# A change to a kernel

A Trainium2 kernel in raw Bass. Each change is traced through the code before it is run; then its result is given, and at the end why.

## The inputs

From the reference program:

~~~python
D_MODEL = 1024
BATCH = 1
SEQ = 1024
DEPTH = 2
DEC_BATCH = 1
DEC_SEQ = 64
PAST_LEN = 2048
CHUNK = 64
N_EVEN = (DEPTH + 1) // 2
N_ODD = DEPTH // 2
PLE_DIM = 256
D_A = D_MODEL // 2
CONV_W = 3
H_F = 8
HD_F = 64
D_F = H_F * HD_F
D_MIX = D_A + D_F
IN_COLS = 3 * D_A + 3 * D_F + H_F
IN_SPLITS = (D_A, 2 * D_A, 3 * D_A, 3 * D_A + D_F, 3 * D_A + 2 * D_F, 3 * D_A + 3 * D_F)
QBLK = 128
HD_R = 64
H_R = D_MODEL // HD_R
LORA_W = 64
LORA_A = 64
LORA_G = 128
D_FF = -(-8 * D_MODEL // (3 * 256)) * 256
NORM_EPS = 1e-6
GN_EPS = 64e-5
L2_EPS = 1e-12
NEG_INF = -1e30
RWKV_NAMES = ('r_mu', 'r_w_r', 'r_w_k', 'r_w_v', 'r_w_o', 'r_w0', 'r_w1', 'r_w2', 'r_a0', 'r_a1', 'r_a2',
              'r_g1', 'r_g2', 'r_k_k', 'r_k_a', 'r_r_k', 'r_ln_w', 'r_ln_b')
kernel_name = 'hybrid_conv_fox_rwkv7_stream_step'
~~~

The reference program's inputs, by name, type and shape:

~~~text
x_prompt: float32 [1, 1024, 1024]
x_sample: float32 [1, 64, 1024]
p_prompt: float32 [2, 1, 1024, 256]
p_sample: float32 [2, 1, 64, 256]
cache_k: float32 [1, 1, 2048, 8, 64]
cache_v: float32 [1, 1, 2048, 8, 64]
cache_logf: float32 [1, 1, 2048, 8]
state_conv: float32 [1, 1, 2, 512]
state_shift: float32 [1, 1, 1024]
state_wkv: float32 [1, 1, 16, 64, 64]
mix_norm_pre: float32 [2, 1024]
mix_norm_post: float32 [2, 1024]
ffn_norm_pre: float32 [2, 1024]
ffn_norm_post: float32 [2, 1024]
e_w_in: float32 [1, 1024, 3080]
e_b_f: float32 [1, 8]
e_conv_w: float32 [1, 3, 512]
e_w_out: float32 [1, 1024, 1024]
r_mu: float32 [1, 6, 1024]
r_w_r: float32 [1, 1024, 1024]
r_w_k: float32 [1, 1024, 1024]
r_w_v: float32 [1, 1024, 1024]
r_w_o: float32 [1, 1024, 1024]
r_w0: float32 [1, 1024]
r_w1: float32 [1, 1024, 64]
r_w2: float32 [1, 64, 1024]
r_a0: float32 [1, 1024]
r_a1: float32 [1, 1024, 64]
r_a2: float32 [1, 64, 1024]
r_g1: float32 [1, 1024, 128]
r_g2: float32 [1, 128, 1024]
r_k_k: float32 [1, 1024]
r_k_a: float32 [1, 1024]
r_r_k: float32 [1, 16, 64]
r_ln_w: float32 [1, 1024]
r_ln_b: float32 [1, 1024]
f_w_gate: float32 [2, 1024, 2816]
f_w_up: float32 [2, 1024, 2816]
f_w_down: float32 [2, 2816, 1024]
ple_norm: float32 [2, 1024]
ple_gate: float32 [2, 1024, 1024]
ple_proj: float32 [2, 256, 1024]
~~~

## The kernel

This version passes the check below. Parts that the changes do not touch are left out, as marked.

~~~python
from contextlib import ExitStack, contextmanager
import numpy as np
import concourse.bass as bass
from concourse import mybir
F32 = mybir.dt.float32
F32R = mybir.dt.float32r
BF16 = mybir.dt.bfloat16
U8 = mybir.dt.uint8
ALU = mybir.AluOpType
ACT = mybir.ActivationFunctionType
AX_X = mybir.AxisListType.X
P = 128
D = 1024
KT = D // P
SEQ, DEC, PAST = 1024, 64, 2048
PAD = 2
P0 = PAD
S0 = PAD + SEQ + PAD
T = S0 + DEC
# ... lines 20 to 27 left out
HALF = NF // 2
PLE = 256
NP_ = PLE // P
HR = 16
NPAIR = HR // 2
C = 64
NCHUNK = SEQ // C
# ... lines 35 to 39 left out
SLOTS = 4
SLOT = HALF * P
WCOLS = KT * P
# ... lines 43 to 53 left out
MIXER = 2 * NF + 4 * KT + 2 * KT
CHUNKS = [3 * 8 + 5, 3 * 8 + 5 + MIXER + 6 + 4 * KT]
NORMED = [2 * KT, 7 * KT]
VEC = ["pre0", "pre1", "post0", "post1", "fpre0", "fpre1", "fpost0", "fpost1", "ple0", "ple1",
       "mu0", "mu1", "mu2", "mu3", "mu4", "mu5", "w0", "a0", "kk", "ka", "rk", "lnw", "lnb", "shift"]
V = {n: i for i, n in enumerate(VEC)}
NV = len(VEC)
# ... lines 61 to 65 left out
class Tally:
    def __init__(self, engine):
        self.engine, self.n, self.per, self.i = engine, {}, {}, None
    def val(self, name, off=0):
        base = self.n.get(name, 0) + off
        if self.per.get(name):
            return self.i * self.per[name] + base
        return base
    def some(self, name, off=0):
        return bool(self.per.get(name)) or self.n.get(name, 0) + off > 0
    def up(self, name, k=1):
        self.n[name] = self.n.get(name, 0) + k
        return self.val(name)
    @contextmanager
    def loop(self, times, **per):
        before = dict(self.n)
        with self.engine.Fori(0, times) as i:
            self.i, self.per = i, per
            yield i
        for name in self.n.keys() | per.keys():
            moved = self.n.get(name, 0) - before.get(name, 0)
            assert moved == per.get(name, 0), (self.engine, name, moved, per.get(name, 0))
            self.n[name] = self.n.get(name, 0) + moved * (times - 1)
        self.i, self.per = None, {}
    def unit(self):
        s = self.n.get("mm_done", 0) % 2
        return s, self.up("mm_done"), self.up(f"read{s}")
# ... lines 93 to 95 left out
    def chunk(self):
        slot = self.n.get("chunk", 0) % SLOTS
        self.up("chunk")
        return slot, self.up(f"w{slot}", 16)
    def skip_chunks(self, chunks):
        for _ in range(chunks):
            self.chunk()
def build_trunk(nc, I, O, stop=99):
    ctx = ExitStack()
    with ctx:
        def sb(name, shape, dt=F32):
            return ctx.enter_context(nc.sbuf_tensor(name, shape, dt))
        def sem(name):
            return ctx.enter_context(nc.semaphore(name))
        def scratch(name, shape):
            return nc.dram_tensor(name, shape, F32, kind="Internal").ap()
        with ExitStack() as rounded:
            Hr, Ar, Br, Wr, TMr, DWr = (rounded.enter_context(nc.sbuf_tensor(n, shape, F32R)) for n, shape in (
                ("H_r", [P, KT, T]), ("A_r", [P, KT, T]), ("B_r", [P, NF, T]), ("W_r", [P, SLOTS, WCOLS]),
                ("TM_r", [P, 4, T]), ("DW_r", [P, 2, DOWN[0] * P])))
        H = sb("H", [P, KT, T])
        A = sb("A", [P, KT, T])
        B = sb("B", [P, NF, T])
        W = sb("W", [P, SLOTS, WCOLS])
        TM = sb("TM", [P, 4, T])
        sb("DW", [P, 2, DOWN[0] * P])
        cst = sb("cst", [P, NCST])
        vec = sb("vec", [P, NV, KT])
# ... lines 124 to 134 left out
        ps = ctx.enter_context(nc.psum_tensor("ps", [P, 8, 512], F32))
        Af = A[:, :, :].rearrange("p a n -> p (a n)")
        Bf = B[:, :, :].rearrange("p a n -> p (a n)")
        Tf = TM[:, :, :].rearrange("p a n -> p (a n)")
        Brf = Br[:, :, :].rearrange("p a n -> p (a n)")
# ... lines 140 to 146 stand in the diff
            return UPPER[t.stage][m % 2]
        def enter(t, stage):
            t.stage, t.n["wh"] = stage, 0
        WV = KT * DA
        wv, wvl, wvh = Bf[:, 8 * T:8 * T + WV], Brf[:, 8 * T:8 * T + WV], Brf[:, 12 * T:12 * T + WV]
        Hf = H[:, :, :].rearrange("p a n -> p (a n)")
        BIAS = [Af[:, SEQ * h:SEQ * h + SEQ] for h in range(HF)]
        TOP = [[Af[:, HF * SEQ + 16 * b + 8 * h:HF * SEQ + 16 * b + 8 * h + 8] for h in range(2)] for b in range(2)]
        QN = Af[:, HF * SEQ + 32:HF * SEQ + 32 + NA * P].rearrange("p (a n) -> p a n", a=NA)
        EXP = [Tf[:, SEQ * j:SEQ * j + SEQ].rearrange("p (h n) -> p h n", h=2) for j in range(3)]
        EXPS = [Tf[:, SEQ * j:SEQ * j + 512].rearrange("p (a h n) -> p a h n", a=4, h=2) for j in range(3)]
        CKT = Tf[:, 3200:3200 + 8 * (8 + NBLK)].rearrange("p (k h) -> p k h", h=HF)
        zcol = Tf[:, 3500:3501]
        MB = [Hf[:, SEQ * f:SEQ * f + SEQ].rearrange("p (h n) -> p h n", h=2) for f in range(2)]
        MBS = [Hf[:, 512 * b:512 * b + P] for b in range(2)]
        cumk = Hf[0:HF, 2 * SEQ:2 * SEQ + NALL]
# ... lines 163 to 211 left out
        def v1(name, kt):
            return vec[:, V[name], kt:kt + 1]
        def c3(ap):
            return ap.rearrange("p (c n) -> p c n", c=NCH)
        def pset(s):
            return ps[:, NCH * s:NCH * s + NCH, 0:CH]
        d_cum = scratch("d_cum", [HF, SEQ])
        d_cums = scratch("d_cums", [HF, NALL])
        d_x = {n: scratch(f"d_{n}", [NPAIR, P, T]) for n in
               ("w", "a", "g", "r", "k", "sum")}
        d_h = scratch("d_h", [P, KT, T])
        d_y = scratch("d_y", [P, KT, T])
        d_bk = scratch("d_bk", [NPAIR, P, (NCHUNK + 1) * P])
        d_ar = scratch("d_ar", [NPAIR, P, (NCHUNK + 1) * P])
        d_v = scratch("d_v", [NPAIR, P, (NCHUNK + 1) * C])
        names = ["setup", "held", "x_in", "mm_done", "read0", "read1", "w_used", "wl_ready", "xh_ready", "xl_ready", "h_out", "h_in", "sq_ready", "sq_used", "rs_ready",
                 "normed", "h_ready", "pe_step", "act_step", "dve_step", "pool_step", "out_done",
# ... lines 229 to 235 stand in the diff
                 "y_out0", "y_out1", "y_in", "y_used", "mid_ready", "mid_hi", "mid_split", "o_all", "l_in", "l_out", "dve_p", "act_p", "pool_p", "gn_ready"]
        S = {n: sem(n) for n in names}
        for j in range(SLOTS):
            S[f"w{j}"] = sem(f"w{j}")
        block = ctx.enter_context(nc.Block())
        @block.sync
        def _(sp):
            t = Tally(sp)
            def chunk(src, n, rows=P):
                w = t.n.get("chunk", 0)
                slot = w % SLOTS
                t.up("chunk")
                if t.some("chunk", -3):
                    sp.wait_ge(S["w_used"], t.val("chunk", -3))
                sp.dma_start(W[0:rows, slot, 0:n], src).then_inc(S[f"w{slot}"], 16)
            for dst, src in ((cst[:, :], I["cst"]), (vec[:, :, :], I["vecs"]), (convw[:, :, :], I["convw"]),
                             (convs[:, :, :], I["convs"]), (bf[:, :], I["bf"]), (TM[:, 3, 0:len(LEVELS) * C], I["lvl"])):
                sp.dma_start(dst, src).then_inc(S["setup"], 16)
            for j in range(KT):
                sp.dma_start(H[:, j, :], I["x"][:, j, :]).then_inc(S["x_in"], 16)
# ... lines 256 to 264 left out
            def channel_mixer(l):
                for half in range(2):
# ... lines 267 to 271 left out
                    with t.loop(KT // 2, chunk=4) as i:
                        for j in range(2):
                            w2 = I["wdown"][l, bass.ds(i * 4 + (2 * j + half), 1)].rearrange("a p n -> (a p) n")
# ... lines 275 to 300 left out
        def _(pe):
# ... lines 302 to 304 left out
            def unit(chunks, xs, cols=P, rows=P, ws=None):
                s, mm, rd = t.unit()
                pe.wait_ge(S[f"read{s}"], t.val(f"read{s}", -1))
                n, total = 0, sum(chunks)
                for count in chunks:
                    w = t.n.get("chunk", 0)
                    slot = w % SLOTS
                    t.up("chunk")
                    t.up("w_used")
                    pe.wait_ge(S[f"w{slot}"], t.up(f"w{slot}", 16))
                    for j in range(count):
                        for c in range(NCH):
                            ins = nc.tensor.matmul(
                                ps[0:cols, NCH * s + c, 0:CH], W[0:rows, slot, j * cols:(j + 1) * cols],
                                xs[n][0:rows, c * CH:(c + 1) * CH], start=(n == 0), stop=(n == total - 1))
                            if j == 0 and c == 0:
                                first_use(ins)
                        n += 1
                ins.then_inc(S["mm_done"], 1)
            def split_unit(xh, xl, cols=P, arriving=False, chunks=(KT,), mids=False):
                s, mm, rd = t.unit()
                pe.wait_ge(S[f"read{s}"], t.val(f"read{s}", -1))
                k0, total = 0, sum(chunks)
                for count in chunks:
                    slot, _ = t.chunk()
                    t.up("w_used")
                    pe.wait_ge(S["wl_ready"], t.up("wl_ready"))
                    wh, wl = wh_of(t), Wr[:, slot, 0:KT * P]
                    for j in range(count):
                        k1 = k0 + j
                        if arriving:
                            pe.wait_ge(S["xl_ready"], t.up("xl_ready"))
                        if mids:
                            pe.wait_ge(S["mid_split"], t.up("mid_split"))
                        for n, (w, x) in enumerate(((wh, xh), (wh, xl), (wl, xh))):
                            for c in range(NCH):
                                ins = nc.tensor.matmul(ps[0:cols, NCH * s + c, 0:CH], w[:, j * cols:(j + 1) * cols],
                                                       x[k1][:, c * CH:(c + 1) * CH],
                                                       start=(k1 == 0 and n == 0), stop=(k1 == total - 1 and n == 2))
                                if j == 0 and n == 0 and c == 0:
                                    first_use(ins)
                    k0 += count
                ins.then_inc(S["mm_done"], 1)
# ... lines 348 to 373 left out
            xl, xh = ([x[:, j, :] for j in range(KT)] for x in (Ar, Hr))
            def split_units(count, xh, xl):
                for j in range(4):
                    split_unit(xh, xl, arriving=(j == 0))
                with t.loop(count // 4 - 1, chunk=4, w_used=4, wl_ready=4, wh=4, mm_done=4, read0=2, read1=2,
                            w0=16, w1=16, w2=16, w3=16):
                    for j in range(4):
                        split_unit(xh, xl)
            def dense8(count):
                with t.loop(count // 4, chunk=4, w_used=4, mm_done=4, read0=2, read1=2, w0=16, w1=16, w2=16, w3=16):
                    for j in range(4):
                        unit([KT], xs)
# ... lines 386 to 550 left out
            def channel_mixer():
# ... lines 552 to 556 left out
                xl, xh = ([x[:, j, :] for j in range(KT)] for x in (Ar, Hr))
                for half in range(2):
# ... lines 559 to 561 left out
                    with t.loop(HALF // 2, chunk=4, w_used=4, wl_ready=4, wh=4, mm_done=4, read0=2, read1=2,
                                w0=16, w1=16, w2=16, w3=16):
# ... lines 564 to 569 left out
                    with t.loop(KT // 2 - 1, chunk=4, w_used=4, wl_ready=4, wh=4, mm_done=2, read0=1, read1=1,
                                w0=16, w1=16, w2=16, w3=16):
# ... lines 572 to 578 left out
                xh = [Br[:, NP_ + j, :] for j in range(KT)]
# ... lines 580 to 584 left out
                with t.loop(KT // 2 - 1, chunk=4, w_used=4, wl_ready=2, wh=2, mm_done=4, read0=2, read1=2,
                            w0=16, w1=16, w2=16, w3=16):
# ... lines 587 to 594 left out
            X = [[B[:, 8 * b + j, :] for j in range(KT)] for b in range(2)]
            def lora(b, first, rows, out):
                pe.wait_ge(S["xn_ready"], t.up("xn_ready", KT))
                unit([KT], X[b], cols=rows)
# ... lines 599 to 601 left out
                slot = w % SLOTS
                t.up("chunk")
                t.up("w_used")
                pe.wait_ge(S[f"w{slot}"], t.up(f"w{slot}", 16))
                for m in range(KT):
                    s, mm, rd = t.unit()
                    pe.wait_ge(S[f"read{s}"], t.val(f"read{s}", -1))
                    for c in range(NCH):
                        ins = nc.tensor.matmul(ps[:, NCH * s + c, 0:CH], W[0:rows, slot, m * P:(m + 1) * P],
                                               out[0:rows, c * CH:(c + 1) * CH], start=True, stop=True)
                        if m == 0 and c == 0:
                            first_use(ins)
                    ins.then_inc(S["mm_done"], 1)
# ... lines 615 to 631 stand in the diff
                pe.wait_ge(S[f"read{s}"], t.val(f"read{s}"))
            def heads(g):
                return [(4 * g + a, a, h, slice(C * h, C * h + C)) for a in range(4) for h in range(2)]
            def await_(name, n=1):
                pe.wait_ge(S[name], t.up(name, n))
                pe.sem_inc(S["held"], 1)
            def gram(c, g):
# ... lines 639 to 643 left out
                pe.sem_inc(S["held"], 1)
# ... lines 645 to 650 left out
            def turn_n(c, g):
# ... lines 652 to 654 left out
                pe.sem_inc(S["held"], 1)
# ... lines 656 to 661 left out
            def token_major(c, g):
                pe.wait_ge(S["tok_read"], t.val("tok_read"))
                pe.wait_ge(S["g_ready"], t.val("g_done"))
                pe.sem_inc(S["held"], 1)
# ... lines 666 to 694 left out
                pe.sem_inc(S["held"], 1)
# ... lines 696 to 713 left out
                pe.sem_inc(S["held"], 1)
# ... lines 715 to 729 left out
            def chunk(c, prepare=True):
                n = c + 1
                y(n, 0, 0)
                turn_n(n, 1)
                from_state(c, 0)
                y(n, 0, 1)
                z(0, 0)
                from_state(c, 1)
                z(0, 1)
                y(n, 1, 0)
                solve(c, 0)
                y(n, 1, 1)
                z(1, 0)
                solve(c, 1)
                token_major(n, 0)
                z(1, 1)
                y(n, 2, 0)
                outputs(c, 0)
                y(n, 2, 1)
                z(2, 0)
                to_state(c, 0)
                token_major(n, 1)
                z(2, 1)
                y(n, 3, 0)
                outputs(c, 1)
                y(n, 3, 1)
                z(3, 0)
                if prepare:
                    gram(c + 2, 0)
                z(3, 1)
                y(n, 4, 0)
                to_state(c, 1)
                y(n, 4, 1)
                z(4, 0)
                if prepare:
                    gram(c + 2, 1)
                z(4, 1)
                if prepare:
                    turn_n(c + 2, 0)
# ... lines 769 to 819 left out
        def _(act):
# ... lines 821 to 948 left out
            def channel_mixer(l):
# ... lines 950 to 954 left out
                def mid_tiles(i, j, at, first=False):
# ... lines 956 to 959 left out
                    nc.scalar.activation(c3(TM[:, j, :]), pset(s), ACT.Silu).then_inc(S[f"read{s}"], 1)
# ... lines 961 to 963 left out
                    nc.scalar.activation(hi, TM[:, j, :], ACT.Copy).then_inc(S["mid_hi"], 1)
                    t.up("mid_hi")
                for half in range(2):
# ... lines 967 to 973 left out
                    if half == 0:
                        for j in range(KT):
# ... lines 976 to 981 left out
                            nc.scalar.activation(c3(TM[:, j % 2, :]), pset(s), ACT.Copy).then_inc(S[f"read{s}"], 1)
# ... lines 983 to 991 left out
                upper([A[:, j, :] for j in range(KT)], [Br[:, NP_ + j, :] for j in range(KT)])
                with t.loop(KT // 2, mm_done=4, read0=2, read1=2, h_ready=2) as i:
                    for j in range(2):
                        s, mm, rd = t.unit()
                        act.wait_ge(S["mm_done"], mm)
                        act.wait_ge(S["h_ready"], t.val("h_ready", -1))
                        nc.scalar.activation(c3(TM[:, j, :]), pset(s), ACT.Sigmoid).then_inc(S[f"read{s}"], 1)
                        t.up("h_ready")
# ... lines 1000 to 1004 left out
                return
            log_and_exp()
            act.wait_ge(S["h_ready"], t.val("h_ready"))
            for j in range(KT):
# ... lines 1009 to 1016 stand in the diff
                    nc.scalar.activation(TM[:, j, :], A[:, kt, :], ACT.Copy,
                                         scale=mub[:, n, kt:kt + 1]).then_inc(S["xn_tmp"], 1)
                    t.up("xn_tmp")
            def stage_first(func, bias):
                for n in range(KT):
# ... lines 1022 to 1024 left out
                    if n >= 4:
                        t.up(f"xs{j}", 16)
                        act.wait_ge(S[f"xs{j}"], t.val(f"xs{j}"))
                    nc.scalar.activation(c3(B[:, 18 + j, :]), pset(s), func,
                                         bias=v1(bias, n)).then_inc(S[f"read{s}"], 1)
            def stage(func=ACT.Copy, bias=None):
                with t.loop(2, mm_done=4, read0=2, read1=2, xs0=16, xs1=16, xs2=16, xs3=16) as i:
                    for j in range(4):
                        s, mm, rd = t.unit()
                        act.wait_ge(S["mm_done"], mm)
                        act.wait_ge(S[f"xs{j}"], t.val(f"xs{j}"))
# ... lines 1036 to 1041 stand in the diff
                nc.scalar.activation(c3(B[:, slot, :])[0:rows], pset(s)[0:rows], func).then_inc(S[f"read{s}"], 1)
            mix(1)
            hidden(16, C, ACT.Tanh)
            mix(4)
            stage_first(ACT.Sigmoid, "w0")
            for j in range(4):
                t.up(f"xs{j}", 16)
            hidden(17, C, ACT.Copy)
            mix(5)
# ... lines 1051 to 1065 stand in the diff
                    nc.scalar.activation(key, L["k"], ACT.Copy,
                                         scale=vec[:, V["kk"], bass.ds(pair, 1)]).then_inc(S["key_scaled"], 1)
                    act.wait_ge(S["key_scaled"], t.up("key_scaled"))
                    nc.scalar.activation(TM[:, 1, :], key, ACT.Square).then_inc(S["key_sq"], 1)
                    t.up("key_sq")
                    nc.scalar.activation(L["w"], L["w"], ACT.Copy, scale=-DECAY).then_inc(S["act_p"], 1)
                    t.up("act_p")
                    t.unit()
                    act.wait_ge(S["key_max"], t.up("key_max"))
                    nc.scalar.activation(TM[:, 3, :], TM[:, 3, :], ACT.Ln).then_inc(S["key_log"], 1)
                    act.wait_ge(S["key_log"], t.up("key_log"))
                    nc.scalar.activation(TM[:, 3, :], TM[:, 3, :], ACT.Exp, scale=-0.5).then_inc(S["key_rn"], 1)
                    act.wait_ge(S["dve_p"], t.up("dve_p"))
                    nc.scalar.activation(expL, cumL, ACT.Exp).then_inc(S["act_p"], 1)
                    nc.scalar.activation(expnL, cumL, ACT.Exp, scale=-1.0).then_inc(S["act_p"], 1)
                    act.wait_ge(S["act_p"], t.up("act_p"))
                    t.up("act_p")
                    for c0, n, o in ((P0, NCHUNK, 0), (S0, 1, NCHUNK)):
                        nc.scalar.activation(eLC[:, bass.ds(pair, 1), o:o + n].rearrange("p a n -> p (a n)"),
                                             expL[:, c0 + C - 1:c0 + C * n:C], ACT.Copy)
                    act.wait_ge(S["dve_p"], t.up("dve_p"))
                    nc.scalar.activation(L["w"], L["w"], ACT.Exp).then_inc(S["act_p"], 1)
# ... lines 1088 to 1096 stand in the diff
            def half_of(bank, o):
                return ps[:, bank, o:o + 256].rearrange("p (a n) -> p a n", a=4)
            def take_y(g):
                act.wait_ge(S["y_done"], t.up("y_done"))
                nc.scalar.activation(Y[:, 4 * g:4 * g + 4, :], half_of(g, 0), ACT.Copy).then_inc(S["y_ready"], 1)
            def turned_n(c, g):
                act.wait_ge(S["n_done"], t.up("n_done"))
                nc.scalar.activation(AB[c % 2][:, 4 * g:4 * g + 4, :], half_of(OUT_BANK, 256 * g), ACT.Copy).then_inc(S["n_ready"], 1)
            def token_major(c, g):
                act.wait_ge(S["tok_done"], t.up("tok_done"))
                for h in range(2):
                    nc.scalar.activation(BKUV[c % 2][:, 4 * g:4 * g + 4, :, C * h:C * h + C],
                                         ps[:, PREP_BANK + h, :].rearrange("p (a j n) -> p a j n", a=4, j=2),
                                         ACT.Copy).then_inc(S["tok_read"], 1)
            def from_state(g):
                act.wait_ge(S["a_done"], t.up("a_done"))
                nc.scalar.activation(P1[:, 4 * g:4 * g + 4, :], half_of(PU_BANK + g, 0), ACT.Copy).then_inc(S["a_ready"], 1)
# ... lines 1114 to 1119 left out
            def outputs(g, at):
                act.wait_ge(S["oo_done"], t.up("oo_done"))
                cols = slice(at, at + C) if isinstance(at, int) else bass.ds(at, C)
                nc.scalar.activation(A[:, 4 * g:4 * g + 4, cols], half_of(OUT_BANK, 256 * g), ACT.Copy).then_inc(S["oo_read"], 1)
            def chunk(c, at, prepare=True):
                n = c + 1
                take_y(0)
                turned_n(n, 1)
                from_state(0)
                take_y(1)
                from_state(1)
                take_y(0)
                solved(c, 0)
                take_y(1)
                solved(c, 1)
                token_major(n, 0)
                take_y(0)
                outputs(0, at)
                take_y(1)
                token_major(n, 1)
                take_y(0)
                outputs(1, at)
                take_y(1)
                take_y(0)
                take_y(1)
                if prepare:
                    turned_n(c + 2, 0)
            act.wait_ge(S["st_ready"], 1)
            act.sem_inc(S["oo_read"], 1)
# ... lines 1149 to 1191 left out
        def _(dve):
            t = Tally(dve)
            def step(ins):
                ins.then_inc(S["dve_step"], 1)
                dve.wait_ge(S["dve_step"], t.up("dve_step"))
            def stt(out, in0, scalar, in1, op0, op1):
                return nc.vector.scalar_tensor_tensor(out=out, in0=in0, scalar=scalar, in1=in1, op0=op0, op1=op1)
# ... lines 1199 to 1222 left out
            def split_chunk(off=0, n=KT * P):
                slot, landed = t.chunk()
# ... lines 1225 to 1229 left out
                w, wh = W[:, slot, 0:n], wh_of(t)[:, 0:n]
                step(nc.vector.tensor_copy(wh, w))
                nc.vector.tensor_tensor(Wr[:, slot, 0:n], w, wh, ALU.subtract).then_inc(S["wl_ready"], 1)
# ... lines 1233 to 1244 left out
                        nc.vector.tensor_tensor(Ar[:, j - 1, :], A[:, j - 1, :], xh[j - 1], ALU.subtract).then_inc(S["xl_ready"], 1)
# ... lines 1246 to 1253 left out
                    nc.vector.tensor_tensor(Br[:, 8 + j, :], B[:, 8 + j, :], Br[:, j, :], ALU.subtract).then_inc(S["xl_ready"], 1)
# ... lines 1255 to 1264 left out
                    nc.vector.tensor_tensor(H[:, j, :], H[:, j, :], A[:, j, :], ALU.add).then_inc(S["h_ready"], 1)
# ... lines 1266 to 1269 left out
            nc.vector.tensor_scalar(mub[:, :, :], vec[:, V["mu0"]:V["mu0"] + 6, :], -1.0, 1.0, ALU.mult,
                                    ALU.add).then_inc(S["setup"], 1)
# ... lines 1272 to 1406 left out
            def channel_mixer(l):
# ... lines 1408 to 1431 left out
                for half in range(2):
# ... lines 1433 to 1435 left out
                    with t.loop(HALF // 2 - 1, mm_done=4, read0=2, read1=2, chunk=4, w0=16, w1=16, w2=16, w3=16, wl_ready=4,
                                wh=4, dve_step=4, mid_hi=2) as i:
# ... lines 1438 to 1441 left out
                    for m in range(KT):
# ... lines 1443 to 1449 left out
                        if half:
# ... lines 1451 to 1453 left out
                            nc.vector.tensor_tensor(c3(A[:, m, :]), pset(s), c3(A[:, m, :]), ALU.add).then_inc(S[f"read{s}"], 1)
# ... lines 1455 to 1461 left out
                def ple_tiles(i, last):
                    for j in range(2):
# ... lines 1464 to 1470 left out
                        nc.vector.tensor_tensor(c3(TM[:, j, :]), pset(s), c3(TM[:, j, :]), ALU.mult).then_inc(S[f"read{s}"], 1)
                        dve.wait_ge(S[f"read{s}"], rd)
                        h = H[:, KT - 2 + j, :] if last else H[:, bass.ds(i * 2 + j, 1), :].rearrange("p a n -> p (a n)")
                        nc.vector.tensor_tensor(h, h, TM[:, j, :], ALU.add).then_inc(S["h_ready"], 1)
                        t.up("h_ready")
                with t.loop(KT // 2 - 1, mm_done=4, read0=2, read1=2, h_ready=2, chunk=4, w0=16, w1=16, w2=16, w3=16,
                            wl_ready=2, wh=2, dve_step=2) as i:
# ... lines 1478 to 1484 left out
            for g, c in enumerate((S0 - PAD - 1, T - 1)):
                ins = nc.vector.tensor_copy(last[:, g, :], A[:, :, c:c + 1].rearrange("p a n -> p (a n)"))
            ins.then_inc(S["shift_in"], 1)
            nc.vector.memset(A[:, :, P0 - 1:P0], 0.0)
            nc.vector.tensor_copy(A[:, :, S0 - 1:S0].rearrange("p a n -> p (a n)"), vec[:, V["shift"], :]).then_inc(S["dve_p"], 1)
            dve.wait_ge(S["dve_p"], t.up("dve_p"))
            mm0 = t.n["mm_done"]
# ... lines 1492 to 1507 stand in the diff
            nc.vector.memset(reset[:, P0:P0 + SEQ:C], 0.0)
            step(nc.vector.memset(reset[:, S0:S0 + 1], 0.0))
            def chunks(ap, n=P, o=0):
                v = ap.rearrange("p (c n) -> p c n", n=n)
# ... lines 1512 to 1524 stand in the diff
                    stt(TM[:, 2, :], L["r"], vec[:, V["rk"], bass.ds(pair, 1)], L["k"], ALU.mult,
                        ALU.mult).then_inc(S["rk_ready"], 1)
                    t.up("rk_ready")
                    s, mm, rd = t.unit()
                    dve.wait_ge(S["mm_done"], mm)
                    nc.vector.tensor_scalar(c3(TM[:, 3, :]), pset(s), L2_EPS * L2_EPS, None,
                                            ALU.max).then_inc(S[f"read{s}"], 1)
                    dve.wait_ge(S[f"read{s}"], rd)
                    dve.sem_inc(S["key_max"], 1)
                    dve.wait_ge(S["act_p"], t.up("act_p"))
                    nc.vector.tensor_tensor_scan(cumL, reset, L["w"], 0.0, ALU.mult, ALU.add).then_inc(S["dve_p"], 1)
                    dve.wait_ge(S["dve_p"], t.up("dve_p"))
                    nc.vector.tensor_tensor(L["w"], cumL, L["w"], ALU.subtract).then_inc(S["dve_p"], 1)
                    t.up("dve_p")
                    dve.wait_ge(S["key_rn"], t.up("key_rn"))
                    nc.vector.tensor_tensor(key, key, TM[:, 3, :], ALU.mult).then_inc(S["rn_used"], 1)
                    dve.wait_ge(S["rn_used"], t.up("rn_used"))
                    step(nc.vector.tensor_tensor(tmpA, key, L["a"], ALU.mult))
                    dve.wait_ge(S["pair_stored"], t.up("pair_stored"))
                    dve.wait_ge(S["act_p"], t.up("act_p"))
                    for dst, x, y in zip(chunks(ar_out, o=C), tokens(L["r"]), tokens(expL)):
                        nc.vector.tensor_tensor(dst, x, y, ALU.mult)
                    dve.wait_ge(S["act_p"], t.up("act_p"))
# ... lines 1548 to 1551 left out
                    dve.wait_ge(S["act_p"], t.up("act_p"))
                    for dst, x, y in zip(chunks(ar_out), tokens(key), tokens(L["w"])):
                        ins = stt(dst, x, -1.0, y, ALU.mult, ALU.mult)
                    ins.then_inc(S["pair_done"], 1)
                    dve.wait_ge(S["pair_done"], t.up("pair_done"))
                    t.skip(2)
            dve.wait_ge(S["pair_stored"], t.up("pair_stored"))
# ... lines 1559 to 1567 left out
            for j in range(2):
                dve.sem_inc(S["c_in"], 1)
# ... lines 1570 to 1574 left out
            def turn_first(c, g):
                dve.wait_ge(S["m_first"], t.up("m_first"))
                dve.sem_inc(S["held"], 1)
                turn_m(c, g)
            def take_z(c, l, g):
                dve.wait_ge(S["z_done"], t.up("z_done"))
                dve.sem_inc(S["held"], 1)
# ... lines 1582 to 1586 left out
                    dve.sem_inc(S["held"], 1)
# ... lines 1588 to 1593 left out
                    dve.sem_inc(S["held"], 1)
                dve.wait_ge(S["g_done"], t.up("g_done"))
                dve.sem_inc(S["held"], 1)
# ... lines 1597 to 1613 left out
            def chunk(c, at, prepare=True):
                n, m = c + 1, c + 2
                turn_first(n, 0)
                turn_first(n, 1)
                for l in range(2):
                    take_z(n, l, 0)
                    take_z(n, l, 1)
                take_z(n, 2, 0)
                new_state(at, 0)
                take_z(n, 2, 1)
                take_z(n, 3, 0)
                if prepare:
                    first_m(m, 0)
                take_z(n, 3, 1)
                if prepare:
                    masked(m, 0, 0)
                new_state(at, 1)
                if prepare:
                    masked(m, 0, 1)
                take_z(n, 4, 0)
                if prepare:
                    first_m(m, 1)
                    masked(m, 1, 0)
                    masked(m, 1, 1)
                take_z(n, 4, 1)
# ... lines 1639 to 1662 left out
            def mean(i):
# ... lines 1664 to 1667 left out
                stt(c3(B[:, 6 + i % 2, :]), pset(s), -1.0 / C, c3(A[:, i, :]), ALU.mult, ALU.add).then_inc(S[f"read{s}"], 1)
                dve.wait_ge(S[f"read{s}"], rd)
                dve.sem_inc(S["mean_in"], 1)
            mean(0)
            for i in range(NPAIR):
# ... lines 1673 to 1676 left out
                dve.wait_ge(S[f"gn_in{i % 2}"], t.up(f"gn_in{i % 2}", 64))
                step(nc.vector.tensor_tensor(vv, bonus, vv, ALU.mult))
                t.unit()
                dve.wait_ge(S["rs_ready"], t.up("rs_ready"))
                stt(dev, dev, v1("lnw", i), TM[:, 2, :], ALU.mult, ALU.mult).then_inc(S["gn_used"], 1)
# ... lines 1682 to 1687 stand in the diff
            t = Tally(pool)
            def store(dst, src):
                pool.dma_start(dst, src).then_inc(S["out_done"], 16)
                t.up("out_done", 16)
# ... lines 1692 to 1694 left out
            pool.wait_ge(S["read0"], t.val("read0"))
            pool.wait_ge(S["read1"], t.val("read1"))
# ... lines 1697 to 1700 left out
            pool.wait_ge(S["read0"], t.val("read0"))
            pool.wait_ge(S["read1"], t.val("read1"))
# ... lines 1703 to 1714 left out
            pool.dma_start(d_cum, Tf[0:HF, NALL:NALL + SEQ]).then_inc(S["cum_out"], 16)
# ... lines 1716 to 1722 left out
            for i in range(NA):
                if i:
                    pool.wait_ge(S["bias_in0"], 32 * i)
                for h in range(2):
                    pool.dma_start(BIAS[2 * i + h], d_c[i:i + 1, h, :].to_broadcast([P, SEQ])).then_inc(S["bias_in0"], 16)
# ... lines 1728 to 1743 left out
            pool.dma_start(H[:, :, :], I["x"]).then_inc(S["h_in"], 16)
            def lend_h(l):
                for j in range(KT):
                    pool.wait_ge(S["h_ready"], 24 * l + j + 1)
                    pool.dma_start(d_h[:, j, :], H[:, j, :]).then_inc(S["h_out"], 16)
# ... lines 1749 to 1758 left out
                for j in range(KT):
                    pool.dma_start(A[:, j, :], d_y[:, j, :]).then_inc(S["y_in"], 16)
                pool.wait_ge(S["h_out"], 16 * KT * (l + 1))
                pool.dma_start(H[:, :, :], d_h).then_inc(S["h_in"], 16)
                t.skip(KT + 2 + 2 * KT)
            def finish_y():
                pool.wait_ge(S["h_ready"], 48)
                pool.sem_inc(S["held"], 1)
                store(O["y"], H[:, :, :])
                pool.wait_ge(S["out_done"], t.val("out_done"))
            lend_h(0)
            if stop < 2:
                pool.wait_ge(S["h_ready"], 24)
                pool.sem_inc(S["held"], 1)
# ... lines 1773 to 1778 stand in the diff
            t.n["mm_done"], t.n["read0"], t.n["read1"] = UPTO, (UPTO + 1) // 2, UPTO // 2
            def keep(name):
                with t.loop(2, mm_done=4, read0=2, read1=2, xs0=16, xs1=16, xs2=16, xs3=16) as i:
                    for j in range(4):
                        s, mm, rd = t.unit()
                        pool.wait_ge(S[f"read{s}"], rd)
                        pool.sem_inc(S["held"], 1)
                        pool.dma_start(d_x[name][bass.ds(i * 4 + j, 1)].rearrange("a p n -> (a p) n"),
                                       B[:, 18 + j, :]).then_inc(S[f"xs{j}"], 16)
                        t.up(f"xs{j}", 16)
            for name in "wag":
# ... lines 1790 to 1796 stand in the diff
            def load_pair(i):
                for n in "rkwa":
                    pool.dma_start(Lb[i % 2][n], d_x[n][i]).then_inc(S[f"l_in{i % 2}"], 16)
            load_pair(0)
            load_pair(1)
            pool.sem_inc(S["sum_stored"], 1)
            pool.sem_inc(S["pair_stored"], 1)
            for i in range(NPAIR):
# ... lines 1805 to 1814 stand in the diff
                pool.wait_ge(S["sum_out"], 16 * i + 16)
                pool.sem_inc(S["sum_stored"], 1)
                pool.wait_ge(S["pair_done"], i + 1)
                pool.dma_start(d_bk[i], bk_out).then_inc(S["b_out"], 16)
                pool.dma_start(d_ar[i], ar_out).then_inc(S["b_out"], 16)
                if i + 2 < NPAIR:
                    load_pair(i + 2)
                pool.wait_ge(S["b_out"], 32 * i + 32)
# ... lines 1823 to 1829 stand in the diff
                                    (d_v, ZV[c % 2][:, :, C:P], C)):
                    cols = slice(at * n, at * n + n) if isinstance(at, int) else bass.ds(at * n, n)
                    pool.dma_start(dst, src.rearrange("a p n -> p a n")[:, :, cols]).then_inc(S[f"zi{c % 2}"], 16)
            def double_chunk(c):
                pool.wait_ge(S[f"zi{c % 2}"], t.up(f"zi{c % 2}", 48))
                pool.sem_inc(S["held"], 1)
# ... lines 1836 to 1840 left out
            def chunk(c, at, prepare=True, load=True):
                pool.wait_ge(S["u_done"], t.up("u_done", 2))
                pool.sem_inc(S["held"], 1)
                if prepare:
                    init_m(c + 2)
                pool.wait_ge(S["tok_done"], t.up("tok_done", 2))
                pool.sem_inc(S["held"], 1)
                if load:
                    load_chunk(c + 3, at + 3)
                    double_chunk(c + 3)
            load_chunk(0, 0)
            load_chunk(1, 1)
            init_m(0)
            init_m(1)
            double_chunk(0)
            double_chunk(1)
# ... lines 1857 to 1862 stand in the diff
            for c in range(12, NCHUNK):
                chunk(c, c, prepare=c + 2 <= NCHUNK, load=c + 3 <= NCHUNK)
            pool.wait_ge(S["c_in"], 2 + 2 * NCHUNK)
            store(O["wkv"][:, 0], ST)
# ... lines 1867 to 1870 left out
            for i in range(NPAIR):
                if i == 2:
                    pool.wait_ge(S["out_done"], t.val("out_done"))
                    pool.sem_inc(S["state_out"], 1)
# ... lines 1875 to 1877 left out
                done = S[f"gn_in{i % 2}"]
                pool.dma_start(sm_, d_x["sum"][i]).then_inc(done, 16)
                pool.dma_start(vv[:, P0:P0 + SEQ], d_v[i, :, 0:SEQ]).then_inc(done, 16)
                pool.dma_start(vv[:, S0:T], d_v[i, :, SEQ:SEQ + C]).then_inc(done, 16)
                pool.dma_start(gate, d_x["g"][i]).then_inc(done, 16)
# ... lines 1883 to 1903 left out
def kernel(**inputs):
    import concourse.bacc as bacc
    from concourse.bass_utils import run_bass_kernel_spmd
    X = {n: np.asarray(a) for n, a in inputs.items()}
# ... lines 1908 to 1933 left out
    down = [X["f_w_down"][l].reshape(2, HALF, P, KT, P).transpose(3, 0, 2, 1, 4).reshape(2 * KT, P, SLOT)
# ... lines 1935 to 1992 left out
~~~

## The check

Each version is built for the chip and then run in the instruction-level simulator with its race detector on. The run must end, and the outputs must be finite and agree with the reference within bounds. A version can fail by a data race, a semaphore race, a deadlock, NaN or inf, wrong values, a read of memory that it has not written, or a refusal by the build. The simulator fills memory that was never written with NaN and refuses most reads of bytes that still belong to an earlier tile. The race detector takes semaphore waits and drains, with what follows from them, as order. Queue order serves between TensorE's matmuls and transposes, except in the row-tile case below; on another engine it does not order a compute instruction's write after an earlier compute instruction's read, whatever the distance. It also counts as data races, when nothing orders them, two engines on one PSUM bank and 32-partition quadrant, reads included; two matmuls from different row tiles of one tiling mode into one bank and quadrant; and two Pool instructions in which different Q7 cores both read or both write the same 16 partitions, the cores being counted from each operand's start partition. A wait on an engine's compute instruction covers its earlier compute instructions. Most reads of SBUF or PSUM bytes last written under another tensor's name are refused, padding included.

## Change 1, to the kernel above

~~~diff
--- before.py
+++ after.py
@@ -140,7 +140,9 @@
         UPPER = {"first": (Br[:, NF - 1, 0:KT * P], TMr[:, 3, 0:KT * P]),
                  "out": (Br[:, 16, 0:KT * P], Br[:, 17, 0:KT * P]),
                  "mixer": (TMr[:, 2, 0:KT * P], TMr[:, 3, 0:KT * P]),
-                 "down": (DWr[:, 0, :], DWr[:, 1, :])}
+                 "down": (DWr[:, 0, :], DWr[:, 1, :]),
+                 "rkv": (TMr[:, 2, 0:KT * P], TMr[:, 3, 0:KT * P]),
+                 "value": (Br[:, 20, 0:KT * P], Br[:, 21, 0:KT * P])}
         def wh_of(t):
             m = t.n.get("wh", 0)
             t.up("wh")
@@ -229,7 +231,7 @@
                  "wv_in", "wv_ready", "v_ready", "tm_free", "ax_ready", "gate_ready", "p_in",
                  "cum_ready", "cum_out", "cum_in", "ckt_done", "ckt_ready", "mb_done", "mb_read", "x_add", "x_ready", "v_done", "r_log", "r_ready", "qn_ready", "sel_ready", "cumk_in", "kv_in2", "kv_in3", "turn_done", "stage_in", "staged", "s_done", "s_read", "p_ready", "e_ready",
                  "pt_done", "pt_read", "o_done", "o_read", "ot_done", "ot_read", "bias_in0", "bias_in1", "kv_in0", "kv_in1", "attn_pair",
-                 "xn_ready", "xn_tmp", "xv0", "xv1", "xv2", "xv3", "xs0", "xs1", "xs2", "xs3", "key_sq", "rk_ready", "gn_in", "dev_sq",
+                 "xn_ready", "xn_tmp", "hs_out", "hs_in", "xs0", "xs1", "xs2", "xs3", "key_sq", "rk_ready", "gn_in", "dev_sq",
                  "b_out", "key_scaled", "sum_out", "pair_done", "pair_stored", "sum_stored", "rn_used", "key_max", "key_log", "key_rn", "l_in0", "l_in1", "gn_in0", "gn_in1", "mean_in", "gn_used", "shift_in", "conv_out",
                  "zi0", "zi1", "z_dup", "g_done", "g_ready", "m_init", "tok_done", "tok_read", "n_done", "n_ready", "mt_done", "mt_ready", "a_done", "a_ready", "u_done", "u_ready", "st_done", "oo_done", "oo_read", "st_read", "m_ready", "m0_ready", "y_done", "y_ready",
                  "z_done", "t_done", "m_first", "c_done", "c_ready", "c_u", "c_st", "c_in", "chunk_done", "st_ready", "state_in", "state_out", "pa_done", "pb_done",
@@ -615,17 +617,21 @@
             lora(0, 0, C, B[:, 16, :])
             lora(1, 0, C, B[:, 17, :])
             lora(0, 0, P, B[:, 16, :])
+            xh = [Hr[:, j, :] for j in range(KT)]
+            xlow = [[Br[:, 8 * b + j, :] for j in range(KT)] for b in range(2)]
+            enter(t, "rkv")
             for n in range(2):
-                pe.wait_ge(S["xn_ready"], t.up("xn_ready", KT))
-                xs = X[(n + 1) % 2]
-                dense8(KT)
-            pe.wait_ge(S["xn_ready"], t.up("xn_ready", KT))
-            xs = X[1]
-            with t.loop(2, mm_done=12, read0=6, read1=6, key_sq=4, rk_ready=4, chunk=4, w_used=4, w0=16, w1=16, w2=16, w3=16):
+                t.up("xn_ready", KT)
+                split_units(KT, xh, xlow[(n + 1) % 2])
+            t.up("xn_ready", KT)
+            enter(t, "value")
+            pe.wait_ge(S["xl_ready"], t.up("xl_ready", KT))
+            with t.loop(2, mm_done=12, read0=6, read1=6, key_sq=4, rk_ready=4, chunk=4, w_used=4, w0=16, w1=16, w2=16, w3=16,
+                        wl_ready=4, wh=4):
                 for u in range(4):
                     pe.wait_ge(S["key_sq"], t.up("key_sq"))
                     sums(k("pair"), TM[:, 1, :])
-                    unit([KT], xs)
+                    split_unit(xh, xlow[1])
                     pe.wait_ge(S["rk_ready"], t.up("rk_ready"))
                     sums(k("pair"), TM[:, 2, :])
             for s in range(2):
@@ -1009,8 +1015,8 @@
                 square(H[:, j, :])
             root()
             act.wait_ge(S["dve_p"], t.up("dve_p"))
-            def mix(n):
-                for kt in range(KT):
+            def mix(n, k0=0, k1=KT):
+                for kt in range(k0, k1):
                     j = t.n.get("xn_tmp", 0) % 2
                     if t.some("xn_tmp", -1):
                         act.wait_ge(S["xn_ready"], t.val("xn_tmp", -1))
@@ -1036,6 +1042,16 @@
                         t.up(f"xs{j}", 16)
                         kw = dict(bias=vec[:, V[bias], bass.ds(i * 4 + j, 1)]) if bias else {}
                         nc.scalar.activation(c3(B[:, 18 + j, :]), pset(s), func, **kw).then_inc(S[f"read{s}"], 1)
+            def staged(n, bufs):
+                j = n % bufs
+                s, mm, rd = t.unit()
+                act.wait_ge(S["mm_done"], mm)
+                act.wait_ge(S[f"xs{j}"], t.val(f"xs{j}"))
+                t.up(f"xs{j}", 16)
+                nc.scalar.activation(c3(B[:, 18 + j, :]), pset(s), ACT.Copy).then_inc(S[f"read{s}"], 1)
+            def upper_mixed(b, kt):
+                act.wait_ge(S["xn_ready"], t.val("xn_tmp", kt + 1 - KT))
+                nc.scalar.activation(Hr[:, kt, :], B[:, 8 * b + kt, :], ACT.Copy).then_inc(S["xh_ready"], 1)
             def hidden(slot, rows, func):
                 s, mm, rd = t.unit()
                 act.wait_ge(S["mm_done"], mm)
@@ -1051,15 +1067,25 @@
             stage(ACT.Sigmoid, bias="a0")
             hidden(16, P, ACT.Sigmoid)
             mix(0)
-            stage()
+            act.wait_ge(S["hs_out"], 16)
+            for n in range(KT):
+                staged(n, 4)
+                upper_mixed(1, n)
             mix(2)
-            stage()
-            mix(3)
-            stage()
+            for n in range(KT):
+                staged(n, 2)
+            for n in range(KT):
+                upper_mixed(0, n)
+            for n in range(KT):
+                if n < 2:
+                    mix(3, 4 * n, 4 * n + 4)
+                staged(n, 2)
+            for n in range(KT):
+                upper_mixed(1, n)
             log_and_exp()
             act.wait_ge(S["xn_ready"], t.val("xn_tmp"))
             with t.loop(2, l_in0=2 * 64, l_in1=2 * 64, act_p=16, dve_p=8, mm_done=12, read0=6, read1=6, key_scaled=4,
-                        key_sq=4, key_max=4, key_log=4, xs0=16, xs1=16, xs2=16, xs3=16) as i:
+                        key_sq=4, key_max=4, key_log=4, xs0=64, xs1=64) as i:
                 for u in range(4):
                     pair, key, L = i * 4 + u, key2[u % 2], Lb[u % 2]
                     act.wait_ge(S[f"l_in{u % 2}"], t.up(f"l_in{u % 2}", 64))
@@ -1088,9 +1114,9 @@
                     t.up("act_p")
                     s, mm, rd = t.unit()
                     act.wait_ge(S["mm_done"], mm)
-                    act.wait_ge(S[f"xs{u}"], t.val(f"xs{u}"))
-                    t.up(f"xs{u}", 16)
-                    nc.scalar.activation(c3(B[:, 18 + u, :]), pset(s), ACT.Copy).then_inc(S[f"read{s}"], 1)
+                    act.wait_ge(S[f"xs{u % 2}"], t.val(f"xs{u % 2}"))
+                    t.up(f"xs{u % 2}", 32)
+                    nc.scalar.activation(c3(B[:, 18 + u % 2, :]), pset(s), ACT.Copy).then_inc(S[f"read{s}"], 1)
                     s, mm, rd = t.unit()
                     act.wait_ge(S["mm_done"], mm)
                     nc.scalar.activation(c3(TM[:, 2, :]), pset(s), ACT.Copy).then_inc(S[f"read{s}"], 1)
@@ -1492,16 +1518,54 @@
             read_by = [mm0 + 1, mm0 + 10, mm0 + 19, mm0 + 35, mm0 + 43, mm0 + 51]
             nc.vector.memset(B[:, 0:16, 0:1], 0.0).then_inc(S["dve_step"], 1)
             dve.wait_ge(S["dve_step"], t.up("dve_step"))
-            for order, n in enumerate((1, 4, 5, 0, 2, 3)):
-                b = order % 2
-                if order >= 2:
+            def mix(order, n, k0=0, k1=KT):
+                if order >= 2 and k0 == 0:
                     dve.wait_ge(S["mm_done"], read_by[order - 2])
-                for kt in range(KT):
+                for kt in range(k0, k1):
                     j = t.n.get("xn_tmp", 0) % 2
                     dve.wait_ge(S["xn_tmp"], t.up("xn_tmp"))
-                    stt(B[:, 8 * b + kt, 1:T], A[:, kt, 0:T - 1], vec[:, V["mu0"] + n, kt:kt + 1], TM[:, j, 1:T],
+                    stt(B[:, 8 * (order % 2) + kt, 1:T], A[:, kt, 0:T - 1], vec[:, V["mu0"] + n, kt:kt + 1], TM[:, j, 1:T],
                         ALU.mult, ALU.add).then_inc(S["xn_ready"], 1)
                     t.up("xn_ready")
+            def lower_mixed(b):
+                for kt in range(KT):
+                    dve.wait_ge(S["xh_ready"], t.up("xh_ready"))
+                    nc.vector.tensor_tensor(Br[:, 8 * b + kt, :], B[:, 8 * b + kt, :], Hr[:, kt, :],
+                                            ALU.subtract).then_inc(S["xl_ready"], 1)
+                    t.up("xl_ready")
+            def split_weights(done):
+                slot, landed = t.chunk()
+                if done:
+                    dve.wait_ge(S["mm_done"], done)
+                dve.wait_ge(S[f"w{slot}"], landed)
+                w, wh = W[:, slot, 0:KT * P], wh_of(t)
+                step(nc.vector.tensor_copy(wh, w))
+                nc.vector.tensor_tensor(Wr[:, slot, 0:KT * P], w, wh, ALU.subtract).then_inc(S["wl_ready"], 1)
+                t.up("wl_ready")
+            t.n["chunk"] = t.n["w0"] = t.n["w1"] = t.n["w2"] = t.n["w3"] = 0
+            t.skip_chunks(CHUNKS[1] - 4 * KT)
+            enter(t, "rkv")
+            mix(0, 1)
+            mix(1, 4)
+            mix(2, 5)
+            mix(3, 0)
+            split_weights(0)
+            lower_mixed(1)
+            split_weights(0)
+            mix(4, 2)
+            for m in range(2, KT + 1):
+                split_weights(mm0 + 27 + m - 1)
+            lower_mixed(0)
+            split_weights(mm0 + 27 + KT)
+            mix(5, 3, 0, 4)
+            split_weights(mm0 + 27 + KT + 1)
+            mix(5, 3, 4, 8)
+            for m in range(KT + 3, 2 * KT):
+                split_weights(mm0 + 27 + m - 1)
+            enter(t, "value")
+            dve.wait_ge(S["xs2"], 96)
+            dve.wait_ge(S["xs3"], 96)
+            lower_mixed(1)
             t.skip(43)
             dve.wait_ge(S["mm_done"], read_by[4])
             step(nc.vector.memset(reset, 1.0))
@@ -1512,13 +1576,15 @@
                 return v[:, 0:NCHUNK, o:o + C], v[:, NCHUNK, o:o + C]
             def tokens(ap):
                 return ap[:, P0:P0 + SEQ].rearrange("p (c n) -> p c n", n=C), ap[:, S0:T]
-            with t.loop(2, l_in0=2 * 64, l_in1=2 * 64, act_p=16, dve_p=8, mm_done=12, read0=6, read1=6, dve_step=12,
-                        key_rn=4, key_scaled=4, rk_ready=4, rn_used=4, pair_stored=4, sum_stored=4, pair_done=4) as i:
+            with t.loop(2, l_in0=2 * 64, l_in1=2 * 64, act_p=16, dve_p=8, mm_done=12, read0=6, read1=6, dve_step=16,
+                        key_rn=4, key_scaled=4, rk_ready=4, rn_used=4, pair_stored=4, sum_stored=4, pair_done=4,
+                        chunk=4, w0=16, w1=16, w2=16, w3=16, wl_ready=4, wh=4) as i:
                 for u in range(4):
                     pair, key, L = i * 4 + u, key2[u % 2], Lb[u % 2]
                     dve.wait_ge(S[f"l_in{u % 2}"], t.up(f"l_in{u % 2}", 64))
                     step(nc.vector.tensor_scalar(tmpA, L["a"], vec[:, V["ka"], bass.ds(pair, 1)],
                                                  kab[:, bass.ds(pair, 1)], ALU.mult, ALU.add))
+                    split_weights(0)
                     dve.wait_ge(S["key_scaled"], t.up("key_scaled"))
                     step(nc.vector.tensor_tensor(L["k"], tmpA, L["k"], ALU.mult))
                     dve.wait_ge(S["sum_stored"], t.up("sum_stored"))
@@ -1682,6 +1748,7 @@
                 dve.wait_ge(S["gn_used"], i + 1)
                 step(stt(dev, dev, v1("lnb", i), vv, ALU.add, ALU.add))
                 nc.vector.tensor_tensor(out, dev, gate, ALU.mult).then_inc(S["gn_ready"], 1)
+            dve.wait_ge(S["hs_in"], 16)
             channel_mixer(1)
         @block.gpsimd
         def _(pool):
@@ -1773,6 +1840,8 @@
                 store(O["y"], H[:, :, :])
                 pool.wait_ge(S["out_done"], t.val("out_done"))
                 return
+            pool.wait_ge(S["h_ready"], 24)
+            pool.dma_start(d_h, H[:, :, :]).then_inc(S["hs_out"], 16)
             pool.wait_ge(S["shift_in"], 1)
             store(O["shift"], last[:, :, :])
             UPTO = 1 + 9 + 8 + 1 + 3 * NA + KT + 2 + 2 * NF + 2 * KT + 2 + 2 * KT + 1
@@ -1790,7 +1859,14 @@
                 t.skip(1)
                 keep(name)
             for name in "rk":
-                keep(name)
+                with t.loop(4, mm_done=2, read0=1, read1=1, xs0=16, xs1=16) as i:
+                    for j in range(2):
+                        s, mm, rd = t.unit()
+                        pool.wait_ge(S[f"read{s}"], rd)
+                        pool.sem_inc(S["held"], 1)
+                        pool.dma_start(d_x[name][bass.ds(i * 2 + j, 1)].rearrange("a p n -> (a p) n"),
+                                       B[:, 18 + j, :]).then_inc(S[f"xs{j}"], 16)
+                        t.up(f"xs{j}", 16)
             for j in range(4):
                 pool.wait_ge(S[f"xs{j}"], t.val(f"xs{j}"))
             pool.wait_ge(S["mm_done"], t.val("mm_done"))
@@ -1805,10 +1881,10 @@
                 t.skip(1)
                 s, mm, rd = t.unit()
                 pool.wait_ge(S[f"read{s}"], rd)
-                j = i % 4
-                pool.dma_start(d_v[i, :, 0:SEQ], B[:, 18 + j, P0:P0 + SEQ]).then_inc(S[f"xv{j}"], 16)
+                j = i % 2
+                pool.dma_start(d_v[i, :, 0:SEQ], B[:, 18 + j, P0:P0 + SEQ]).then_inc(S[f"xs{j}"], 16)
                 pool.dma_start(d_v[i, :, SEQ:SEQ + C], B[:, 18 + j, S0:T]).then_inc(S[f"xs{j}"], 16)
-                t.up(f"xs{j}", 16)
+                t.up(f"xs{j}", 32)
                 s, mm, rd = t.unit()
                 pool.wait_ge(S[f"read{s}"], rd)
                 pool.dma_start(d_x["sum"][i], TM[:, 2, :]).then_inc(S["sum_out"], 16)
@@ -1823,7 +1899,6 @@
                 pool.sem_inc(S["pair_stored"], 1)
             for j in range(4):
                 pool.wait_ge(S[f"xs{j}"], t.val(f"xs{j}"))
-                pool.wait_ge(S[f"xv{j}"], 32)
             pool.wait_ge(S["st_ready"], 1)
             def load_chunk(c, at):
                 for src, dst, n in ((d_bk, ZB[c % 2][:, :, 0:P], P), (d_ar, ZA[c % 4][:, :, C:C + P], P),
@@ -1857,6 +1932,8 @@
             pool.wait_ge(S["tok_done"], t.up("tok_done", 2))
             load_chunk(2, 2)
             double_chunk(2)
+            pool.wait_ge(S["hs_out"], 16)
+            pool.dma_start(H[:, :, :], d_h).then_inc(S["hs_in"], 16)
             with t.loop(3, u_done=8, tok_done=8, zi0=96, zi1=96) as i:
                 for c in range(4):
                     chunk(c, i * 4 + c)
~~~

### Trace

1. The hunks in order.
- `UPPER` gains "rkv" (`TMr` rows 2, 3) and "value" (`Br` rows 20, 21).
- Semaphores `xv0..3` go; `hs_out`, `hs_in` come.
- PE: the r, k, v units become split units reading `Hr[:, j]` and `Br[:, 8b+j]`.
- ACT `mix` takes a range of `kt`.
- ACT gains `staged` (PSUM to `B[:, 18+j]`) and `upper_mixed` (`B[:, 8b+kt, :]` to `Hr[:, kt, :]`, raising `xh_ready`).
- ACT order is rebuilt; loop counts `xs0=64, xs1=64`.
- ACT value staging uses rows 18, 19, in steps of 32.
- DVE gains `mix`, `lower_mixed` (writes `Br[:, 8b+kt, :]`), `split_weights`, and waits `xs2`, `xs3` at 96.
- DVE pair loop: one `split_weights(0)` per pair, `dve_step=16`.
- DVE waits `hs_in` before `channel_mixer(1)`.
- Pool saves `H` to `d_h` on `hs_out`.
- Pool stores r, k from two rows.
- Pool stores v on `xs{i % 2}` only.
- The `xv` waits are removed.
- Pool restores `H` on `hs_in`.

2. Unit numbers. Each lora is one unit plus eight: w is mm0+1..9, a is mm0+10..18, g is mm0+19..27. Then r is mm0+28..35 and k is mm0+36..43, which agrees with `read_by` (35, 43) and `t.skip(43)`.

3. Chunk counts. With NF = 2816/128 = 22, MIXER = 92 and `CHUNKS[1]` = 159, so DVE starts at chunk 127. Taking the last 32 as r, k, v and the output projection, 127 is r0; the SP chunk list is left out. The `split_weights` calls before "value" are m = 0, 1, 2..8, 9, 10, 11..15, sixteen in all, equal to PE's two `split_units(KT, ...)`. The loops move `wh` by 4, so the parity in `wh_of` holds across trips. `dve_step` is 12 + 4 = 16, as declared.

4. Is an upper-weight buffer overwritten while PE reads it? Chunk m reuses the buffer of chunk m-2, read by unit mm0+28+(m-2) = mm0+26+m. The wait is `mm0 + 27 + m - 1`, the same number. For m=2 it is mm0+28, for m=9 `mm0 + 27 + KT` = mm0+35, for m=10 mm0+36, for m=15 mm0+41. In the pair loop, the split of pair p follows `dve.wait_ge(S["mm_done"], mm)` on the key sum of pair p-1, which PE issues after the value unit of p-2; a wait on an engine's compute instruction covers its earlier compute instructions. No overwrite is early.

5. The `xs` counts. After w each stands at 32 and after a at 64. `staged(n, 4)` for g waits 64 then 80 and leaves 96. `xs2` and `xs3` stop at 96, the value DVE waits for before writing `Br[:, 20]` and `Br[:, 21]`. r takes `xs0`, `xs1` from 96 to 160 and k to 224; Pool's loop of 4 trips × 16 matches. In the value stage two DMAs share one semaphore, and ACT waits 224, 256, 288, 320. The Trainium skill, DMA: Bandwidth & Descriptors, warns that a partial count on a shared semaphore proves nothing; these waits take both DMAs in full, and no further DMA on that semaphore is issued until ACT refills the row. This also replaces the removed `xv` waits.

6. `H` lent out as `Hr`. Pool reads `H` after `h_ready` 24; ACT waits `hs_out` 16 before the first `upper_mixed`. The DVE work ahead of the `dve_p` increment is covered by `act.wait_ge(S["dve_p"], ...)`. `upper_mixed(0, n)` follows `staged` of r7, which waited `mm_done` mm0+35, so PE has finished with `Hr`, and DVE's reads come before `xl_ready`, which PE waited on. The same holds at mm0+43 for the last round. PE and DVE read `Hr` only after ACT wrote the whole row under that name.

7. Can the new order deadlock? ACT's g loop waits `xn_ready` 25+kt, supplied by DVE `mix(3, 0)`, which needs only mm0+10 and `xn_tmp`. `lower_mixed(1)` then gets eight `xh_ready`. DVE `mix(4, 2)` needs mm0+19 and ACT `mix(2)`, which comes next on ACT. Unit r0 needs `wl_ready` and `xl_ready`, both raised already. For k, DVE runs `lower_mixed(0)`, split 9, `mix(5, 3, 0, 4)`, then split 10 waiting mm0+36. Beyond `wl_ready` and `xl_ready`, raised already, unit k0 needs only the PSUM read of r6, done earlier. ACT's `mix(3, 4, 8)` needs `xn_ready` 43, 44, then 45 and 46, which follow split 10. Nothing waits in a circle. The earlier tallies of `xh_ready`, `xl_ready` and `wl_ready` lie in lines left out.

8. Who writes column 0 of `B` rows 0..15, and under which name? `nc.vector.memset(B[:, 0:16, 0:1], 0.0)` runs once, and `mix` writes only `B[:, 8 * (order % 2) + kt, 1:T]`. The new readers take the full row: `B[:, 8 * b + kt, :]`.
- Round r (b=1): column 0 of rows 8..15 comes from the memset under `B`, so `upper_mixed(1, n)` and `lower_mixed(1)` read legally. `lower_mixed(1)` then writes `Br[:, 8 + kt, :]`, all T columns, column 0 included, under the name `B_r`.
- Round k (b=0): rows 0..7 still carry the memset in column 0, so these reads are legal too.
- Round v (b=1): `mix(5, 3, ...)` rewrites columns 1..T-1 of rows 8..15 under `B`. No printed line rewrites column 0. `Br` and `B` share bytes, as the in-place split of `W` into `Wr` shows.

So the last `upper_mixed(1, 0)` reads `B[:, 8, 0]`, last written as `B_r`. The value there is 0 − 0 = 0 and would be harmless numerically, but the check refuses such a ScalarE read of bytes last written under another tensor's name, padding included. This happens on every schedule, right after `staged` of k7.

9. Write-after-read on rows 8..15. `mix(5, 3, 0, 4)` waits `read_by[3]` = mm0+35, the last PE read of `Br` rows 8..15; ACT's reads were covered by `xh_ready`. Rows 0..7 are rewritten after mm0+19, the g lora read. These are ordered.

10. Remaining places. ACT writing a float32r output and DVE subtracting into `Br` are SBUF operands starting at partition 0, with matching shapes [P, T]. The restore of `H` comes after `tok_done`, later than every value unit, and DVE waits `hs_in`. Whether the scan stage or the value stage keeps other buffers in `H` or in `B` rows 20, 21 is decided in lines left out; any fault there comes after step 8's read.

11. Weighing. Counts, buffer reuse and ordering close on printed lines up to the end of the k units. The first certain fault is the read of column 0 of `B` rows 8..15 in the value round, whose last writer used `B_r`. A build assertion or a tally mismatch in omitted lines is possible but nothing printed points to one. The forecast is a refused read of memory held under another tensor's name.

Verdict before the run: it reads memory that it has not written, or goes out of bounds (chance of passing: 7 in 100).

### Result

The version read memory that it had not written, or went out of bounds.

~~~text
RuntimeError: Attempt to read data for sbuf tensor B (id: 14) accessed memory that's potentially conflicting with
  - B_r (line 113, 
~~~

## Trying a fix

Step 8 found it: the message's `B` and `B_r` are its two names. Column 0 of rows 8..15 stays `B_r` because `mix` starts at 1. The message is cut after line 113, so step 8 supplies the row. A memset under `B`, after mm0+35, must precede the value mix.

~~~diff
--- before.py
+++ after.py
@@ -1558,4 +1558,5 @@
             lower_mixed(0)
             split_weights(mm0 + 27 + KT)
+            step(nc.vector.memset(B[:, 8:16, 0:1], 0.0))
             mix(5, 3, 0, 4)
             split_weights(mm0 + 27 + KT + 1)
~~~

The memset follows a split that waits for mm0+35, so PE has read all r rows; `xh_ready` covers the ACT reads. ACT's later reads wait on `xn_ready` increments that come after it. `step` keeps its own count, outside any loop. Rows 0..7 are read as `B` only before they become `B_r`. The remaining risk is a second fault in the pair loop, the scan or left-out aliases of rows 20 and 21. Chance of passing: 77 in 100.

The patched version passed the check.

The pass confirms the fix and its place after the mm0+35 wait, in the simulator; the patched version was not run on a chip. Column 0 holds zero before and after, so it only quiets the check, for one more memset and wait. "Must precede the value mix" is too strong: it may also follow the value mix, if it completes before the sixteenth split raises `wl_ready`, because unit k7 waits for that count and ACT stages k7 before it reads these rows. The forecast's "only before" neglects `mean`, which rewrites rows 6, 7 as `B`; their later reads are likely, in left-out lines.

## Why change 1 failed

The deciding rule is the check's own: most reads of bytes last written under another tensor's name are refused, padding included. The message does not print the instruction, so the ScalarE read in the last `upper_mixed` loop is likely the one refused.

Before the change, no printed line wrote `Br` rows 8..15 between the one-time memset and the reads through `X`, so column 0 kept its name. By the code it held 0 − 0 = 0 afterwards too; a chip would read the same zero (not run).

The trace in hindsight. Step 8 decided the case and holds.

Step 3's placing of r0 at chunk 127 and its NF = 22 rested on left-out lines, as did the earlier tallies of `xh_ready`, `xl_ready` and `wl_ready` in step 7. Step 10's doubt about other buffers in `H` or in `B` rows 20, 21 also rested on left-out lines. The patched version keeps all of these lines unchanged, so the result settles those doubts and the possible build assertion of step 11 for the simulator only.

To carry over. When a change writes a full row through an aliased name (`Br` over `B`) and the row is later refilled only in part under the first name, check each column of the next full-row read for the name of its last writer. Include padding columns that a one-time memset set.
